# A change to a kernel

A Trainium2 kernel in raw Bass. Each change is traced through the code before it is run; then its result is given, and at the end why.

## The inputs

From the reference program:

~~~python
D_MODEL = 1024
BATCH = 1
SEQ = 512
DEPTH = 2
GLA_HEADS = 4
GLA_DK = 64
GLA_DV = 128
GLA_RANK = 16
GLA_TAU = 16.0
GLA_CHUNK = 64
DIFF_HEADS = 4
DIFF_DH = 64
DIFF_DV = 2 * DIFF_DH
Q_BLOCK = 128
A_QK = GLA_HEADS * GLA_DK
A_V = GLA_HEADS * GLA_DV
B_QK = DIFF_HEADS * 2 * DIFF_DH
B_V = DIFF_HEADS * DIFF_DV
EVEN_IN = 2 * A_QK + 2 * A_V + GLA_RANK + 2 * B_QK + B_V
EVEN_MIX = A_V + B_V
DIL_PATTERNS = ((128, 1), (512, 4), (2048, 16))
DIL_GROUPS = 3
DIL_HEADS = 4
DIL_DH = 128
ODD_IN = DIL_GROUPS * 3 * DIL_HEADS * DIL_DH
ODD_MIX = DIL_HEADS * DIL_DH
D_FF = 2816
CONV_W = 3
EPS = 1e-6
N_EVEN = (DEPTH + 1) // 2
N_ODD = DEPTH // 2
GRID_W = 64
CTX_LEN = 256
HEAD_DIM = 64
ATTN_WIDTH = D_MODEL // 2
N_Q_HEADS = ATTN_WIDTH // HEAD_DIM
N_KV_HEADS = 2
Q_GROUP = N_Q_HEADS // N_KV_HEADS
KV_WIDTH = N_KV_HEADS * HEAD_DIM
ATTN_SCALE = HEAD_DIM ** -0.5
ROPE_THETA = 10000.0
POOL_WINDOWS = (2, 4, 8, 16)
POOL_WIDTH = D_MODEL - ATTN_WIDTH
CHUNK = 128
N_MOD = 9
def setup_inputs(seed=0):
    out = dict(first_inputs(seed))
    for name, value in second_inputs(seed + 1).items():
        if name != "x":
            out[name + "_2"] = value
    return out
def setup_inputs(seed=0):
    import zlib
    import numpy as np
    out = dict(_drawn_inputs(seed))
    spreads = {}
    factors = {'norm_ffn': 2.999,
     'ev_b_a': 2.961,
     'ev_gla_gain': 6.311,
     'ev_dq_gain': 4.566,
     'ev_dk_gain': 4.969,
     'ev_lq1': 6.184,
     'ev_lk1': 8.0,
     'ev_diff_gain': 4.793,
     'od_q_gain': 8.0,
     'od_k_gain': 8.0,
     'ffn_conv_b': 6.192,
     'ctx_2': 8.0,
     'c_ctx_2': 4.253,
     'b_mod_2': 5.589,
     'norm_g_2': 3.245,
     'qk_norm_g_2': 8.0,
     'pool_scale_2': 8.0,
     'v_norm_g_2': 21.575,
     'b_sp_2': 31.081,
     'ev_lq2': 8.0,
     'ev_lk2': 8.0}
    for name, (base, spread) in spreads.items():
        noise = np.random.default_rng([zlib.crc32(name.encode()), seed]).standard_normal(out[name].shape)
        drawn = base * np.exp(spread * noise) if base else spread * noise
        out[name] = __import__('jax').numpy.asarray(drawn.astype(out[name].dtype))
    for name, factor in factors.items():
        out[name] = (out[name] * factor).astype(out[name].dtype)
    return out
~~~

## The kernel

This version passes the check below. Parts that the changes do not touch are left out, as marked.

~~~python
from contextlib import ExitStack
import numpy as np
import concourse.bass as bass
from concourse import mybir
F32 = mybir.dt.float32
F32R = mybir.dt.float32r
U32 = mybir.dt.uint32
ALU = mybir.AluOpType
ACT = mybir.ActivationFunctionType
AX_X = mybir.AxisListType.X
P = 128
D = 1024
DC = D // P
S = 512
TT = S // P
CTX = 256
FF = 2816
FC = FF // P
SLAB = 2048
# ... lines 20 to 37 left out
HALVED = {"cffn0": ("even_out", 0, "conv0"), "mix1": ("conv0", 30, "odd_in0"), "cffn1": ("odd_out", 0, "conv1"),
          "m01": ("ffn00", 30, "a_in"), "m02": ("a_out", 0, "ffn01"), "m10": ("ffn01", 30, "ffn10"),
          "m11": ("ffn10", 30, "c_in"), "m12": ("c_out", 0, "ffn11")}
EXTRA = {}
for _name, (_last, _i, _next) in HALVED.items():
    assert PLAN[_next][0] == PLAN[_last][0] + _i + 4
# ... lines 44 to 54 stand in the diff
    SQ_AT[_name], SUM_AT[_name], STAT_AT[_name] = _a, _b, _c
    _a, _b, _c = _a + len(SUMS[_name]), _b + len(SUMS[_name]) - 1, _c + (2 if _name in HALVED else 1)
HALVED_ROUNDS = {NORM_ROUND[n] for n in HALVED}
HALVED_AT = {NORM_ROUND[n]: HALVED[n][:2] for n in HALVED}
# ... lines 59 to 65 left out
def written(r, c, first_half=False):
    return ROUND[r] + c + 1 + (4 if r in HALVED_ROUNDS and c >= 4 and not first_half else 0)
# ... lines 68 to 74 stand in the diff
    _n += _k
PC = {}
_n = 0
for _name, _k in [("eps", 1), ("norm_mix", 16), ("norm_ffn", 16), ("conv_w", 2 * 3 * 2 * FC), ("conv_b", 2 * 2 * FC),
# ... lines 79 to 90 left out
SM_MAX, SM_SUM = 8, 12
# ... lines 92 to 98 left out
def build(nc, stream, mod_stream, c_rows, params, xT, ctxT, keep, k_even, k_odd, k_a, w_a2, pool_w, w_spT, b_sp, out):
    def ts(i, n):
        return bass.ts(i, n)
    with ExitStack() as es:
        def sb(name, shape, dt=F32):
            return es.enter_context(nc.sbuf_tensor(name, shape, dt))
        def sem(name):
            return es.enter_context(nc.semaphore(name))
        x = sb("x", [P, DC, S])
        h_hi = sb("h_hi", [P, DC, S], F32R)
        h_lo = sb("h_lo", [P, DC, S], F32R)
# ... lines 110 to 115 left out
        rstd = sb("rstd", [P, 2, S])
# ... lines 117 to 124 left out
        crow = sb("crow", [P, 2, D])
# ... lines 126 to 130 left out
        def scope(tensors):
            made = []
            with ExitStack() as own:
# ... lines 134 to 145 stand in the diff
            ("aq", [P, 2, S]), ("ak", [P, 2, S]), ("sag", [P, 4, S]), ("bq", [P, 4, S]), ("bk", [P, 4, S]),
            ("av", [P, TT, S]), ("bv", [P, TT, S]), ("arT", [16, S]), ("wa2", [16, 256]), ("ke", [P, NEVEN]),
# ... lines 148 to 158 left out
        _, hc_hi, hc_lo = scope([("below_hc", [P, 26 * S + 224]), ("hc_hi", [P, DC, CTX], F32R),
                                 ("hc_lo", [P, DC, CTX], F32R)])
        u, vt, wsp, bsp, sv, vss = scope([
# ... lines 162 to 169 left out
        whi_done = sem("whi_done")
        wlo_done = sem("wlo_done")
        wlo_pool_done = sem("wlo_pool_done")
        slab_done = sem("slab_done")
        half_done = sem("half_done")
        stg_ready = sem("stg_ready")
# ... lines 176 to 182 stand in the diff
        sum_done = sem("sum_done")
# ... lines 184 to 189 stand in the diff
        act_step = sem("act_step")
        pool_step = sem("pool_step")
# ... lines 192 to 194 left out
        ctx_loaded = sem("ctx_loaded")
        mod_loaded = [sem("mod_loaded0"), sem("mod_loaded1")]
        mod_col = sem("mod_col")
        crow_loaded = sem("crow_loaded")
# ... lines 199 to 202 left out
        def att_sems(n):
            return {k: sem(f"{n}_{k}") for k in ("scores", "negmax", "probs", "weights", "turned", "copied", "mixed",
                                                 "taken")}
        def hn_sems(n):
            return {k: sem(f"{n}_{k}") for k in ("sq", "stat", "rstd", "out")}
# ... lines 208 to 219 left out
        cmix = {k: sem(f"cmix_{k}") for k in ("ss", "rs", "v", "mixed", "sv")}
        DIFF_U = [(hd, t) for hd in range(4) for t in range(TT)]
        ODD_U = [(hh, r) for hh in range(2) for r in range(4)]
        A_U = [(hd, t) for hd in range(8) for t in range(TT)]
        def slab_of(name, i=0):
            return PLAN[name][0] + i
# ... lines 226 to 232 stand in the diff
            return xhi[:, EXTRA[s]] if s in EXTRA else whi[:, s % 2]
        def w_lo(s):
            return xlo[:, EXTRA[s]] if s in EXTRA else wlo[:, s % 2]
        nf, nmx = PC["norm_ffn"], PC["norm_mix"]
        PLAIN = {"mix0": nmx, "cffn0": nf, "mix1": nmx + 8, "cffn1": nf + 8}
        ADAPTED = {"ctx0": (0, 0, 1), "ctx1": (1, 24, 1), "m00": (2, 0, 0), "m01": (3, 24, 0), "m02": (4, 48, 0),
                   "m10": (5, 72, 0), "m11": (6, 96, 0), "m12": (7, 120, 0)}
        def norm_scale(norm, c):
            if norm in PLAIN:
                return par[:, PLAIN[norm] + c:PLAIN[norm] + c + 1]
            return modA[:, ADAPTED[norm][0], c:c + 1]
        def norm_shift(norm, c):
            if norm in PLAIN:
                return None
            _, k, w = ADAPTED[norm]
            return modT[:, k + c, w:w + 1]
        def projections_taken(e, name):
            end = PLAN[name][0] + PLAN[name][1]
            e.wait_ge(whi_done, end + 2)
            e.wait_ge(wlo_done, end + 2)
# ... lines 253 to 259 stand in the diff
                sp.wait_ge(wlo_done, s - 1)
                sp.wait_ge(wlo_pool_done, s - 1)
                sp.dma_start(raw[:, slot, :], at).then_inc(raw_loaded[slot], 16)
# ... lines 263 to 271 left out
            sp.wait_ge(stg_ready, SPLIT["conv1"][0] + 1)
            sp.dma_start(cx[:], ctxT.rearrange("(c p) t -> p c t", p=P)).then_inc(ctx_loaded, 16)
            loads(first, NSLAB)
            for c in range(DC):
                sp.wait_ge(x_written, written(("ffn11", 2), c))
                sp.dma_start(out[c * P:(c + 1) * P, :], x[:, c, :]).then_inc(stored, 16)
            sp.wait_ge(stored, 16 * DC)
        @block.tensor
        def _(pe):
            mm = nc.tensor.matmul
            def slab_split(s):
                pe.wait_ge(whi_done, s + 1)
                pe.wait_ge(wlo_done, s + 1)
                pe.wait_ge(wlo_pool_done, s + 1)
# ... lines 286 to 291 left out
            def half_out(s, kc, K, js, a_hi, a_lo, at):
                h, lo = w_hi(s), w_lo(s)
                for j in js:
                    w = slice(kc * 256 + j * P, kc * 256 + (j + 1) * P)
                    last = three(acc[s % 2][j][:, at:at + HS], h[:, w], lo[:, w], a_hi[:, kc, at:at + HS],
                                 a_lo[:, kc, at:at + HS], kc == 0, kc == K - 1)
                return last
            def unit_ready(norm, u):
                pe.wait_ge(hi_done, SPLIT[norm][0] + u + 1)
                pe.wait_ge(lo_done, SPLIT[norm][0] + u + 1)
            def stat(norm, k):
                cnt = len(SUMS[norm]) - 1
                a, b = (0, TOKENS[norm]) if norm not in HALVED else (k * HS, k * HS + HS)
                pe.wait_ge(sum_done, SUM_AT[norm] + (7 if norm in HALVED and k == 0 else cnt))
                if STAT_AT[norm]:
                    pe.wait_ge(rstd_ready, STAT_AT[norm])
                mm(aux[0][:, a:b], mean_of[D], ss[:, a:b], start=True, stop=True).then_inc(stat_done, 1)
# ... lines 309 to 314 stand in the diff
                    unit_ready(norm, kc)
                    for i in range(2):
                        half_out(n0 + i, kc, DC, js[i], h_hi, h_lo, 0)
                    if norm in HALVED and kc == 4:
                        stat(norm, 1)
                for i in range(2):
# ... lines 321 to 324 left out
                    last.then_inc(slab_done, 1)
# ... lines 326 to 345 left out
            def slab_out(s, slot, a_hi, a_lo, K, T, js=(0, 1), split0=None):
                slab_split(s)
                for kc in range(K):
                    if split0 is not None:
                        pe.wait_ge(hi_done, split0 + kc + 1)
                        pe.wait_ge(lo_done, split0 + kc + 1)
                    for j in js:
                        o = acc[slot][j][:, 0:T]
                        hi, lo = w_tile(whi, slot, kc, j), w_tile(wlo, slot, kc, j)
                        mm(o, hi, a_hi[:, kc, 0:T], start=(kc == 0), stop=False)
                        mm(o, hi, a_lo[:, kc, 0:T], start=False, stop=False)
                        last = mm(o, lo, a_hi[:, kc, 0:T], start=False, stop=(kc == K - 1))
                last.then_inc(slab_done, 1)
            def slab_tokens(s, slot, tiles, col0=0, ncol=256):
                slab_split(s)
                for i, tok in enumerate(tiles):
                    o = acc[slot][i // 2][:, 256 * (i % 2):256 * (i % 2) + ncol]
                    for kc in range(DC):
                        w_h = whi[:, slot, kc * 256 + col0:kc * 256 + col0 + ncol]
                        w_l = wlo[:, slot, kc * 256 + col0:kc * 256 + col0 + ncol]
                        a_h, a_l = h_hi[:, kc, tok], h_lo[:, kc, tok]
                        mm(o, a_h, w_h, start=(kc == 0), stop=False)
                        mm(o, a_l, w_h, start=False, stop=False)
                        last = mm(o, a_h, w_l, start=False, stop=(kc == DC - 1))
                last.then_inc(slab_done, 1)
            def slabs(s0, n, a_hi, a_lo, K, T, split0=None):
                peel = min(2, n) if split0 is not None else 0
                for i in range(peel):
                    slab_out(s0 + i, (s0 + i) % 2, a_hi, a_lo, K, T, split0=split0 if i == 0 else None)
                if (n - peel) // 2 > 1:
                    with pe.Fori(0, (n - peel) // 2) as i:
                        for j in range(2):
                            s = s0 + peel + j
                            slab_out(s + 2 * i, s % 2, a_hi, a_lo, K, T)
                    rest = s0 + peel + (n - peel) // 2 * 2
                else:
# ... lines 382 to 388 stand in the diff
                if middle:
                    stat(middle, 0)
                slabs(s + 2, 6, h_hi, h_lo, DC, T)
                slabs(s + 8, 8, h_hi, h_lo, DC, T)
# ... lines 393 to 402 stand in the diff
                for i in tiles:
                    n = HN[name][0] + i
                    pe.wait_ge(hn["sq"], n + 1)
                    mm(aux[n % 2][:, 0:T], mean_of[width], sq[:, n % 2, 0:T], start=True, stop=True)\
                        .then_inc(hn["stat"], 1)
# ... lines 408 to 444 left out
            toks = [slice(t * P, (t + 1) * P) for t in range(TT)]
# ... lines 446 to 523 left out
            for ps in range(2):
# ... lines 525 to 551 left out
                        last = mm(o, v, oWT[:, n % 2, b * P:(b + 1) * P], start=(b == 0), stop=(b == 5))
                    return last
# ... lines 554 to 564 stand in the diff
            head_stats("a", [0, 1], 64)
            slot = (s + 2) % 2
            slab_split(s + 2)
# ... lines 568 to 579 left out
            last.then_inc(slab_done, 1)
            pe.wait_ge(stage_loaded, 80)
# ... lines 582 to 636 left out
            pe.wait_ge(stg_ready, SPLIT["a"][0] + 8)
            halved("m02", h_hi, h_lo, DC, SPLIT["a"][0])
            ffn("ffn01", S, lead=2)
            last_halved("ffn01", "m10")
# ... lines 641 to 650 stand in the diff
                if g >= 2:
                    pe.wait_ge(cmix["sv"], g - 1)
                for t in range(TT):
                    last = mm(aux[2 + g % 2][:, t * P:(t + 1) * P], vt[:, t, g * P:(g + 1) * P], wsp[:, g, :],
                              start=True, stop=True)
                last.then_inc(cmix["mixed"], 1)
# ... lines 657 to 660 left out
        def _(act):
# ... lines 662 to 667 left out
            def split_next(s, i2=0):
                if s + 2 < NSLAB:
                    act.wait_ge(raw_loaded[s % 2], 16 * ((s + 2) // 2 + 1) + 8 * i2)
                    act.wait_ge(slab_done, s + 1 + i2)
                    A(whi[:, s % 2, :], raw[:, s % 2, :], ACT.Copy).then_inc(whi_done, 1)
            def square(norm, k):
                c, a, b = SUMS[norm][k]
                x_ready(act, norm, c, first_half=(a == 0 and b == HS and norm in HALVED))
                if k == 0:
                    if STAT_AT[norm]:
                        act.wait_ge(stat_done, STAT_AT[norm])
                    dst = ss[:, a:b]
                else:
                    if k >= 3:
                        act.wait_ge(sum_done, SUM_AT[norm] + k - 2)
                    dst = sq[:, k % 2, a:b]
                A(dst, res[TOKENS[norm]][:, c, a:b], ACT.Square).then_inc(sq_ready, 1)
            def split_extra(s):
                act.wait_ge(raw_loaded[s % 2], 16 * (s // 2 + 1))
                A(w_hi(s), raw[:, s % 2, :], ACT.Copy).then_inc(whi_done, 1)
# ... lines 688 to 694 left out
            def inverse(name, k=0):
                a, b = (0, TOKENS[name]) if name not in HALVED else (k * HS, k * HS + HS)
                act.wait_ge(stat_done, STAT_AT[name] + k + 1)
                if hn_count[0]:
                    act.wait_ge(hn["out"], hn_count[0])
                r = rstd[:, RSTD_SLOT[name], a:b]
                inv_rms(aux[0][:, a:b], r, r).then_inc(rstd_ready, 1)
            def unit_hi(norm, u):
                c, a, b = UNITS[norm][u]
                n = SPLIT[norm][0] + u
                act.wait_ge(stg_ready, n + 1)
                shift = norm_shift(norm, c)
                if shift is None:
                    A(h_hi[:, c, a:b], stgh[:, u % 4, :], ACT.Copy).then_inc(hi_done, 1)
                else:
                    A(h_hi[:, c, a:b], stgh[:, u % 4, :], ACT.Identity, bias=shift).then_inc(hi_done, 1)
            def halved(norm, then=None):
                s0 = slab_of(*HALVED[norm][:2])
                for i in range(2):
# ... lines 714 to 724 stand in the diff
                for u in range(4):
                    unit_hi(norm, u)
                square(norm, 10)
# ... lines 728 to 739 left out
            def head_square(n, src, T=S):
                if n >= 2:
                    act.wait_ge(hn["stat"], n - 1)
                A(sq[:, n % 2, 0:T], src, ACT.Square).then_inc(hn["sq"], 1)
            def head_inverse(n, T=S):
                act.wait_ge(hn["stat"], n + 1)
# ... lines 746 to 749 left out
            def head_step(name, i, s, srcs):
# ... lines 751 to 754 left out
                act.wait_ge(whi_done, s + 3)
# ... lines 756 to 770 left out
            def mod_load(m, used, i2, per):
                act.wait_ge(mod_col, used + 2 * i2)
                if isinstance(i2, int):
                    src = mod_stream[m]
# ... lines 775 to 781 stand in the diff
                    g, v = acc[slot][0][:, 0:T], acc[slot][1][:, 0:T]
# ... lines 783 to 786 left out
                    act.wait_ge(slab_done, s + 1 + i2)
                    if kind == "conv":
                        wc = PC["conv_w"] + layer * 3 * 2 * FC
                        bc = PC["conv_b"] + layer * 2 * FC
                        act.wait_ge(stg_ready, n - 1 + i2)
                        A(cg[:, b, 0:T], g, ACT.Identity, scale=par[:, bass.ds(wc + 2 * 2 * FC + c + i2, 1)],
                          bias=par[:, bass.ds(bc + c + i2, 1)]).then_inc(center_done, 1)
                        A(cv[:, b, 0:T], v, ACT.Identity, scale=par[:, bass.ds(wc + 2 * 2 * FC + FC + c + i2, 1)],
                          bias=par[:, bass.ds(bc + FC + c + i2, 1)]).then_inc(center_done, 1)
                    else:
                        act.wait_ge(stg_ready, n - 1 + i2)
                        A(sg[:, b, 0:T], g, ACT.Silu).then_inc(silu_done, 1)
# ... lines 799 to 801 left out
                    if kind == "conv":
                        act.wait_ge(tap_done, 4 * (CONV_CH[name] + c) + 2 + 4 * i2)
                        A(sg[:, b, 0:T], cg[:, b, 0:T], ACT.Silu).then_inc(silu_done, 1)
# ... lines 805 to 808 left out
                def up(s, c0, cnt, slot_mid, between=None):
# ... lines 810 to 815 left out
                    with act.Fori(0, (cnt - tail) // 2 - 1) as i:
                        for j in range(2):
                            chunk(s + 2 + j, (s + j) % 2, c0 + 2 + j, 2 * i, n0 + c0 + 2 + j,
                                  mid_hi[:, slot_mid, bass.ds(2 * i + 2 + j, 1), 0:T])
                    for j in range(cnt - tail, cnt):
# ... lines 821 to 839 stand in the diff
                    if n >= n0 + 2:
                        act.wait_ge(sems["weights"], n - 1)
                    b = n % 2
                    for c in range(ncomp):
                        w = width(n)
                        last = A(p_ap[:, b, c * S:c * S + w], flat[b][:, c * S:c * S + w], ACT.Exp, scale=scale,
                                 bias=small[:, SM_MAX + 2 * b + c:SM_MAX + 2 * b + c + 1],
# ... lines 847 to 859 left out
            def take(name, i, dst, w=S):
                s = slab_of(name, i)
                act.wait_ge(slab_done, s + 1)
                if dst is not None:
                    A(dst, acc[s % 2][0][0:dst.shape[0], 0:w], ACT.Copy)
# ... lines 865 to 873 stand in the diff
            for b in range(2):
                act.wait_ge(raw_loaded[b], 16)
                A(whi[:, b, :], raw[:, b, :], ACT.Copy).then_inc(whi_done, 1)
            load_ln_exp()
# ... lines 878 to 883 stand in the diff
            for i in range(2):
                s = slab_of("even_in", 3 + i)
                act.wait_ge(slab_done, s + 1)
# ... lines 887 to 889 left out
            act.wait_ge(crow_loaded, 16)
            A(crow[:], crow[:], ACT.Silu).then_inc(crow_ready, 1)
# ... lines 892 to 897 left out
            def gla_pair(p):
# ... lines 899 to 903 left out
                A(kk[:, p, :], gt[:, 1, :], ACT.Ln, bias=ones[:, 0:1]).then_inc(gla["abs"], 1)
# ... lines 905 to 939 left out
            act.wait_ge(slab_done, slab_of("odd_in0"))
            act.dma_start(ko[:], k_odd).then_inc(stage_loaded, 16)
            for ps in range(2):
# ... lines 943 to 949 left out
                for g in range(3):
                    s = slab_of(nm, 6 + g)
                    act.wait_ge(slab_done, s + 1)
# ... lines 953 to 957 left out
                attention(sem_odd, 8 * ps, 8 * ps + 8, lambda n: 768, 1, 128.0 ** -0.5, oP, oWT)
# ... lines 959 to 984 stand in the diff
            act.dma_start(ka[:], k_a).then_inc(stage_loaded, 16)
# ... lines 986 to 988 left out
            act.dma_start(wpool[:], pool_w.rearrange("g p n -> p g n")).then_inc(stage_loaded, 16)
            act.wait_ge(ctx_normed, 8)
            for c in range(4):
                A(hc_hi[:, c, :], cx[:, c, :], ACT.Copy).then_inc(hc_hi_done, 1)
            take("a_in", 2, kall[:, CTX:])
            head_step("a", 4, slab_of("a_in", 2), [kall[:, CTX:]])
            for c in range(4, 8):
                A(hc_hi[:, c, :], cx[:, c, :], ACT.Copy).then_inc(hc_hi_done, 1)
# ... lines 997 to 999 left out
            act.wait_ge(slab_done, slab_of("ctx_kv") + 1)
# ... lines 1001 to 1006 left out
            for j in range(8):
                split_hi(SPLIT["a"][0] + j, h_hi[:, j, :])
            halved("m02", ACT.Silu)
            ffn("ffn01", "swiglu", S, 0)
            halved("m10", ACT.Silu)
            ffn("ffn10", "swiglu", S, 0)
            halved("m11", ACT.Gelu_apprx_tanh)
# ... lines 1014 to 1034 stand in the diff
                act.wait_ge(cmix["ss"], t + 1)
            link(A(vss[:, 4:8], vss[:, 0:4], ACT.Ln, scale=1.0 / D, bias=par[:, PC["eps"]:PC["eps"] + 1]))
            A(vss[:, 8:12], vss[:, 4:8], ACT.Exp, scale=-0.5).then_inc(cmix["rs"], 1)
# ... lines 1038 to 1043 stand in the diff
            ffn("ffn11", "swiglu", S, 0)
            last_round(slab_of("ffn11", 30))
        @block.vector
        def _(dve):
# ... lines 1048 to 1054 left out
            def split_next(s, i2=0):
                if s + 2 < NSLAB:
                    dve.wait_ge(whi_done, s + 3 + i2)
                    dve.wait_ge(slab_done, s + 1 + i2)
                    V.tensor_tensor(wlo[:, s % 2, 0:WD], raw[:, s % 2, 0:WD], whi[:, s % 2, 0:WD].bitcast(F32),
                                    ALU.subtract).then_inc(wlo_done, 1)
# ... lines 1061 to 1064 left out
            def split_extra(s):
                dve.wait_ge(whi_done, s + 1)
                V.tensor_tensor(w_lo(s)[:, 0:WD], raw[:, s % 2, 0:WD], w_hi(s)[:, 0:WD].bitcast(F32),
                                ALU.subtract).then_inc(wlo_done, 1)
# ... lines 1069 to 1095 left out
            def units(norm):
                cnt = len(UNITS[norm])
                for u in range(cnt):
                    unit_y(norm, u)
                    if u:
                        unit_lo(norm, u - 1)
                unit_lo(norm, cnt - 1)
            def residual_half(s, r, gate, first_half, order):
                if first_half:
                    dve.wait_ge(half_done, order)
                else:
                    dve.wait_ge(slab_done, s + 1)
# ... lines 1108 to 1120 left out
            def halved(norm, gate):
                r, s0 = NORM_ROUND[norm], slab_of(*HALVED[norm][:2])
                halves = 2 * list(HALVED).index(norm)
                for i in range(2):
                    residual((s0, i), r, S, gate)
# ... lines 1126 to 1137 stand in the diff
                unit_lo(norm, 0)
                unit_y(norm, 2)
# ... lines 1140 to 1179 left out
            def mod_bias(name):
                cm, m0, per, q0 = MOD[name]
                n = per * (FC - cm)
                dve.wait_ge(mod_col, q0 + 2 * (FC - cm))
# ... lines 1184 to 1187 left out
            def adapt(norms, halves):
                for n, ly, j, w in norms:
                    k = 72 * ly + 8 * (3 * j + 1)
                    g = par[:, PC["norm_g"] + 24 * ly + 8 * j:PC["norm_g"] + 24 * ly + 8 * j + 8]
                    V.scalar_tensor_tensor(out=modA[:, n, :], in0=modT[:, k:k + 8, w], scalar=1.0, in1=g, op0=ALU.add,
                                           op1=ALU.mult).then_inc(small_ready, 1)
                for n, ly, j, w in halves:
                    k = 72 * ly + 8 * (3 * j + 2)
                    V.tensor_scalar(gates[:, n, :], modT[:, k:k + 8, w], 1.0 if j == 1 else 0.5, None, ALU.mult)\
# ... lines 1197 to 1203 stand in the diff
                    g, v = acc[slot][0], acc[slot][1]
                    if kind == "conv":
                        wc = PC["conv_w"] + layer * 3 * 2 * FC
                        k0 = CONV_CH[name] + c
                        for h, (buf, ps) in enumerate(((cg, g), (cv, v))):
                            dve.wait_ge(center_done, 2 * k0 + h + 1 + 2 * i2)
                            for tap, sh in ((1, 1), (0, 2)):
                                if sh == 2:
                                    dve.wait_ge(tap_done, 4 * k0 + 2 * h + 1 + 4 * i2)
                                V.scalar_tensor_tensor(
                                    out=buf[:, b, sh:T], in0=ps[:, 0:T - sh],
                                    scalar=par[:, bass.ds(wc + tap * 2 * FC + h * FC + c + i2, 1)],
                                    in1=buf[:, b, sh:T], op0=ALU.mult, op1=ALU.add).then_inc(tap_done, 1)
# ... lines 1217 to 1224 left out
                    V.tensor_tensor(stg[:, b, 0:T], sg[:, b, 0:T], right, ALU.mult).then_inc(stg_ready, 1)
# ... lines 1226 to 1237 left out
                        for j in range(2):
                            chunk(s + 2 + j, (s + j) % 2, c0 + 2 + j, 2 * i, n0 + c0 + 2 + j)
# ... lines 1240 to 1245 stand in the diff
                up(s0 + 20, 16, 6)
                round_(s0 + 26, 1)
                if name in MOD:
# ... lines 1249 to 1261 stand in the diff
                V.scalar_tensor_tensor(out=dst, in0=src, scalar=gain, in1=rstd[:, n % 2, 0:T], op0=ALU.mult,
                                       op1=ALU.mult).then_inc(hn["out"], 1)
# ... lines 1264 to 1266 left out
            def attention(sems, n0, end, ncomp, scale, p_ap, w_ap, nblocks, after):
                def negmax(n):
# ... lines 1269 to 1279 left out
                    V.tensor_scalar(small[:, SM_MAX + 2 * b:SM_MAX + 2 * b + ncomp], small[:, 40:40 + ncomp], -scale, None,
                                    ALU.mult).then_inc(sems["negmax"], 1)
# ... lines 1282 to 1435 left out
            for ps in range(2):
# ... lines 1437 to 1455 left out
                if ps == 0:
                    dve.wait_ge(stage_loaded, 48)
# ... lines 1458 to 1471 left out
            def before_last_round():
# ... lines 1473 to 1481 stand in the diff
                    link(V.scalar_tensor_tensor(out=cx[:, c, :], in0=cx[:, c, :], scalar=norm_scale("ctx1", c),
# ... lines 1483 to 1490 stand in the diff
            halved("m01", 1)
            def a_out(i):
                t_ = qa[:, i, :] if i < 4 else kall[:, CTX:]
                g = qn if i < 4 else qn + 1
                head_out("a", i, t_, par[:, g:g + 1], t_)
            def rotary(i):
# ... lines 1497 to 1502 left out
                V.tensor_tensor(t_, rot[:, 0, :], rot[:, 1, :], ALU.add).then_inc(rope["done"], 1)
# ... lines 1504 to 1542 left out
            for g in range(4):
# ... lines 1544 to 1546 left out
                V.tensor_scalar(stg[:, (n0 + 4 + g) % 2, :], acc[g // 2][g % 2][:], par[:, pc:pc + 1], None,
                                ALU.mult).then_inc(stg_ready, 1)
            halved("m02", 2)
            ffn("ffn01", "swiglu", S, 0, 3,
                early=lambda: adapt([(5, 1, 0, 0), (6, 1, 1, 0)], [(4, 1, 0, 0), (5, 1, 1, 0)]))
            halved("m10", 3)
            ffn("ffn10", "swiglu", S, 0, 4, early=lambda: adapt([(7, 1, 2, 0)], [(6, 1, 2, 0)]))
            halved("m11", 4)
            for i in range(8):
# ... lines 1556 to 1565 stand in the diff
                dve.wait_ge(cmix["mixed"], g + 1)
                src = aux[2 + g % 2][:].rearrange("p (t n) -> p t n", n=P)
                V.scalar_tensor_tensor(out=sv[:, g % 2, :].rearrange("p (t n) -> p t n", n=P), in0=src,
                                       scalar=par[:, vn + g:vn + g + 1],
                                       in1=bsp[:, g:g + 1, :].to_broadcast([P, TT, P]), op0=ALU.mult, op1=ALU.add)\
                    .then_inc(cmix["sv"], 1)
                dve.wait_ge(cmix["sv"], g + 1)
                stg_free(n0 + g)
                V.tensor_tensor(stg[:, (n0 + g) % 2, :], sv[:, g % 2, :], u[:, g, :], ALU.mult).then_inc(stg_ready, 1)
# ... lines 1575 to 1578 left out
        def _(pool):
# ... lines 1580 to 1592 left out
            def split_extra(s):
                pool.wait_ge(whi_done, s + 1)
                G.tensor_tensor(w_lo(s)[:, WD:], raw[:, s % 2, WD:], w_hi(s)[:, WD:].bitcast(F32), ALU.subtract)\
                    .then_inc(wlo_pool_done, 1)
# ... lines 1597 to 1614 left out
            def split_h(name, T=S, first=0, count=8):
# ... lines 1616 to 1620 left out
            def ffn(name, T):
                s0, n0 = slab_of(name), SPLIT[name][0]
                def up(s, c0, cnt, slot_mid):
                    with pool.Fori(0, cnt // 2) as i:
                        for j in range(2):
                            split_w((s + j) % 2, s + j + 3 + 2 * i, s + j + 1 + 2 * i)
                            pool.wait_ge(hi_done, n0 + c0 + j + 1 + 2 * i)
                            G.tensor_tensor(mid_lo[:, slot_mid, bass.ds(2 * i + j, 1), 0:T],
                                            stg[:, (n0 + c0 + j) % 2, 0:T].unsqueeze(1),
                                            mid_hi[:, slot_mid, bass.ds(2 * i + j, 1), 0:T].bitcast(F32),
                                            ALU.subtract).then_inc(lo_done, 1)
                up(s0, 0, 8, 0)
                up(s0 + 8, 8, 8, 1)
                splits(s0 + 16, 4)
                up(s0 + 20, 16, 6, 0)
                splits(s0 + 26, 4)
                splits(s0 + 30, 4)
# ... lines 1638 to 1691 left out
def wide(w, at, n):
    return [slab(w, [(at + 256 * i, at + 256 * i + 256)]) for i in range(n)]
def weight_stream(i):
# ... lines 1695 to 1713 left out
    s += [slab(wa, pair[0:4]), slab(wa, pair[4:8])] + wide(wa, 512, 1) + wide(wa, 768, 2)
    s += wide(wa, 512, 1)
    woa = g["w_out_a_2"][0]
# ... lines 1717 to 1723 stand in the diff
def modulation_stream(w_mod):
    w = np.asarray(w_mod).reshape(2, D, N_MOD * DC, P).transpose(0, 2, 3, 1)
# ... lines 1726 to 1808 left out
~~~

## The check

Each version is built for the chip and then run in the instruction-level simulator with its race detector on. The run must end, and the outputs must be finite and agree with the reference within bounds. A version can fail by a data race, a semaphore race, a deadlock, NaN or inf, wrong values, a read of memory that it has not written, or a refusal by the build. The simulator fills memory that was never written with NaN and refuses most reads of bytes that still belong to an earlier tile.

## Change 1, to the kernel above

~~~diff
--- before.py
+++ after.py
@@ -44,11 +44,15 @@
     for _j in range(2):
         EXTRA[PLAN[_next][0] + _j] = _j
 HS = S // 2
+PAD_MID = 456
 RSTD_SLOT = {n: 1 if n == "m00" else 0 for n in NORM}
 TOKENS = {n: CTX if n in ("ctx0", "ctx1") else S for n in NORM}
 SUMS = {n: [(c, 0, S) for c in range(4)] + [(c, a, a + HS) for a in (0, HS) for c in range(4, 8)] if n in HALVED
         else [(c, 0, TOKENS[n]) for c in range(8)] for n in NORM}
 UNITS = {n: [(c, a, a + HS) for a in range(0, TOKENS[n], HS) for c in range(8)] for n in NORM}
+UNITS["m00"] = UNITS["m00"][8:] + UNITS["m00"][:8]
+def m00_units_at(k):
+    return range(2 * k, 2 * k + 2) if k < 4 else range(k + 4, k + 5)
 SQ_AT, SUM_AT, STAT_AT = {}, {}, {}
 _a = _b = _c = 0
 for _name in NORM:
@@ -68,7 +72,7 @@
 SPLIT = {}
 _n = 0
 for _name, _k in [("mix0", 16), ("even", 8), ("cffn0", 16), ("conv0", FC), ("mix1", 16), ("odd", 4), ("cffn1", 16),
-                  ("conv1", FC), ("ctx0", 8), ("ctx_ffn", FC), ("m00", 16), ("ffn00", FC), ("m01", 16),
+                  ("conv1", FC), ("ctx0", 8), ("ctx_ffn", FC), ("ffn00", FC), ("m01", 16),
                   ("a", 8), ("m02", 16), ("ffn01", FC), ("m10", 16), ("ffn10", FC), ("m11", 16), ("c", 8), ("m12", 16),
                   ("ffn11", FC)]:
     SPLIT[_name] = (_n, _k)
@@ -134,12 +138,12 @@
                 for name, shape, *dt in tensors:
                     made.append(own.enter_context(nc.sbuf_tensor(name, shape, dt[0] if dt else F32)))
             return made
-        mid_hi, mid_lo, sg, cg, cv = scope([
-            ("mid_hi", [P, 2, 8, S], F32R), ("mid_lo", [P, 2, 8, S], F32R), ("sg", [P, 2, S]),
+        _, mid_hi, mid_lo, sg, cg, cv = scope([
+            ("below_mid", [P, PAD_MID]), ("mid_hi", [P, 2, 8, S], F32R), ("mid_lo", [P, 2, 8, S], F32R), ("sg", [P, 2, S]),
             ("cg", [P, 2, S]), ("cv", [P, 2, S])])
-        _, cx = scope([("below_cx", [P, 38 * S]), ("cx", [P, DC, CTX])])
+        _, cx = scope([("below_cx", [P, PAD_MID + 38 * S]), ("cx", [P, DC, CTX])])
         res = {S: x, CTX: cx}
-        _, xhi, _, xlo = scope([("below_xhi", [P, 8 * S]), ("xhi", [P, 2, SLAB], F32R), ("below_xlo", [P, 8 * S]),
+        _, xhi, _, xlo = scope([("below_xhi", [P, PAD_MID + 8 * S]), ("xhi", [P, 2, SLAB], F32R), ("below_xlo", [P, 8 * S]),
                                 ("xlo", [P, 2, SLAB], F32R)])
         stgh = stg[:].rearrange("p b (h n) -> p (b h) n", n=HS)
         (aq, ak, sag, bq, bk, av, bv, arT, wa2, ke, gt, decay, attm, gb, kk, kkT, gst) = scope([
@@ -176,7 +180,7 @@
         hi_done = sem("hi_done")
         lo_done = sem("lo_done")
         x_written = sem("x_written")
-        x_loaded = sem("x_loaded")
+        x_loaded = [sem(f"x_loaded{c}") for c in range(DC)]
         par_loaded = sem("par_loaded")
         stage_loaded = sem("stage_loaded")
         sq_ready = sem("sq_ready")
@@ -184,6 +188,9 @@
         hc_hi_done = sem("hc_hi_done")
         hc_lo_done = sem("hc_lo_done")
         ctx_normed = sem("ctx_normed")
+        m00_y = sem("m00_y")
+        m00_hi = sem("m00_hi")
+        m00_lo = sem("m00_lo")
         stat_done = sem("stat_done")
         rstd_ready = sem("rstd_ready")
         dve_step = sem("dve_step")
@@ -226,7 +233,7 @@
         def x_ready(e, norm, c, first_half=False):
             r = NORM_ROUND[norm]
             if r is None:
-                e.wait_ge(ctx_loaded if norm == "ctx0" else x_loaded, 16)
+                e.wait_ge(ctx_loaded if norm == "ctx0" else x_loaded[c], 16)
             else:
                 e.wait_ge(x_written, written(r, c, first_half))
         def w_hi(s):
@@ -253,7 +260,8 @@
         block = es.enter_context(nc.Block())
         @block.sync
         def _(sp):
-            sp.dma_start(x[:], xT.rearrange("(c p) t -> p c t", p=P)).then_inc(x_loaded, 16)
+            for c in range(DC):
+                sp.dma_start(x[:, c, :], xT[c * P:(c + 1) * P, :]).then_inc(x_loaded[c], 16)
             for s in range(2):
                 sp.dma_start(raw[:, s, :], stream[s]).then_inc(raw_loaded[s], 16)
             def load(s, slot, at):
@@ -309,6 +317,17 @@
             def first_pair(norm, js0=(0, 1)):
                 n0 = slab_of(HALVED[norm][2]) if norm in HALVED else slab_of("even_in")
                 js = (js0, (0, 1))
+                if norm not in HALVED:
+                    for at in (0, HS):
+                        for i in range(2):
+                            slab_split(n0 + i)
+                            for kc in range(DC):
+                                if i == 0:
+                                    unit_ready(norm, 8 * at // HS + kc)
+                                last = half_out(n0 + i, kc, DC, js[i], h_hi, h_lo, at)
+                            if at:
+                                last.then_inc(slab_done, 1)
+                    return
                 for i in range(2):
                     slab_split(n0 + i)
                 for kc in range(DC):
@@ -382,7 +401,7 @@
                     rest = s0 + peel
                 for s in range(rest, s0 + n):
                     slab_out(s, s % 2, a_hi, a_lo, K, T)
-            def ffn(name, T, split_h=None, lead=0, middle=None, early=None):
+            def ffn(name, T, split_h=None, lead=0, middle=None):
                 s, n0 = slab_of(name), SPLIT[name][0]
                 if not lead:
                     slabs(s, 2, h_hi, h_lo, DC, T, split0=split_h)
@@ -393,10 +412,13 @@
                 slabs(s + 16, 4, mid_hi[:, 0], mid_lo[:, 0], 8, T, split0=n0)
                 slabs(s + 20, 6, h_hi, h_lo, DC, T)
                 slabs(s + 26, 4, mid_hi[:, 1], mid_lo[:, 1], 8, T, split0=n0 + 8)
-                if early:
-                    stat(early, 0)
-            def last_round(name, T):
-                slabs(slab_of(name, 30), 4, mid_hi[:, 0], mid_lo[:, 0], 6, T, split0=SPLIT[name][0] + 16)
+            def last_round(name, T, after=None):
+                s = slab_of(name, 30)
+                for i in range(4):
+                    slab_out(s + i, (s + i) % 2, mid_hi[:, 0], mid_lo[:, 0], 6, T,
+                             split0=SPLIT[name][0] + 16 if i == 0 else None)
+                    if after and i == 0:
+                        stat(after, 0)
             def last_halved(name, norm):
                 halved(norm, mid_hi[:, 0], mid_lo[:, 0], 6, SPLIT[name][0] + 16)
             def head_stats(name, tiles, width, T=S):
@@ -554,11 +576,12 @@
                 pe.wait_ge(masks_ready, 3)
                 attention(sem_odd, 8 * ps, 8 * ps + 8, odd_scores, lambda n: 6, oW, odd_mix)
             halved("cffn1", h_hi, h_lo, 4, SPLIT["odd"][0])
-            ffn("conv1", S, lead=2, early="ctx0")
-            last_round("conv1", S)
+            ffn("conv1", S, lead=2)
+            last_round("conv1", S, after="ctx0")
             ffn("ctx_ffn", CTX, split_h=SPLIT["ctx0"][0], middle="m00")
             last_round("ctx_ffn", CTX)
-            unit_ready("m00", 15)
+            pe.wait_ge(m00_hi, 16)
+            pe.wait_ge(m00_lo, 16)
             ffn("ffn00", S, middle="ctx1")
             last_halved("ffn00", "m01")
             s = slab_of("a_in")
@@ -641,10 +664,10 @@
             ffn("ffn10", S, lead=2)
             last_halved("ffn10", "m11")
             s = slab_of("c_in")
-            for i in range(2, 4):
+            for i in range(2, 6):
+                slab_tokens(s + i, (s + i) % 2, toks)
+            for i in (6, 7):
                 slab_out(s + i, (s + i) % 2, h_hi, h_lo, DC, S)
-            for i in range(4):
-                slab_tokens(s + 4 + i, (s + 4 + i) % 2, toks)
             pe.wait_ge(cmix["v"], TT)
             pe.wait_ge(stage_loaded, 112)
             for g in range(8):
@@ -714,11 +737,13 @@
                     split_next(s0 + i)
                     square(norm, 2 * i)
                     square(norm, 2 * i + 1)
-                for i in range(2):
-                    split_extra(s0 + 4 + i)
+                split_extra(s0 + 4)
                 load_ln_exp()
-                for k in range(4, 8):
-                    square(norm, k)
+                square(norm, 4)
+                square(norm, 5)
+                split_extra(s0 + 5)
+                square(norm, 6)
+                square(norm, 7)
                 inverse(norm, 0)
                 square(norm, 8)
                 square(norm, 9)
@@ -775,7 +800,7 @@
                 else:
                     src = mod_stream[bass.ds(m + per * i2, 1), :, :].rearrange("a p n -> (a p) n")
                 act.dma_start(mraw[:, m % 2], src).then_inc(mod_loaded[m % 2], 16)
-            def ffn(name, kind, T, layer, middle=None, early=None):
+            def ffn(name, kind, T, layer, middle=None, early=None, each=None):
                 s0, n0 = slab_of(name), SPLIT[name][0]
                 def chunk(s, slot, c, i2, n, dst):
                     b = n % 2
@@ -821,19 +846,25 @@
                         chunk(s + j, (s + j) % 2, c0 + j, 0, n0 + c0 + j, mid_hi[:, slot_mid, j, 0:T])
                 up(s0, 0, 8, 0, middle)
                 up(s0 + 8, 8, 8, 1)
-                for s in range(s0 + 16, s0 + 20):
-                    split_next(s)
+                for i in range(4):
+                    split_next(s0 + 16 + i)
+                    if each:
+                        each(i)
                 up(s0 + 20, 16, 6, 0)
-                for s in range(s0 + 26, s0 + 30):
-                    split_next(s)
+                for i in range(4):
+                    split_next(s0 + 26 + i)
+                    if each:
+                        each(4 + i)
                 if early:
                     early()
-            def last_round(s0, norm=None):
+            def last_round(s0, norm=None, each=None):
                 for i in range(4):
                     split_next(s0 + i)
                     if norm:
                         square(norm, 2 * i)
                         square(norm, 2 * i + 1)
+                    if each:
+                        each(8 + i)
             def attention(sems, n0, end, width, ncomp, scale, p_ap, wt_ap):
                 def expo(n):
                     act.wait_ge(sems["negmax"], n + 1)
@@ -865,9 +896,6 @@
                 split_next(s)
             act.dma_start(par[:], params).then_inc(par_loaded, 16)
             act.dma_start(kp[:], keep).then_inc(par_loaded, 16)
-            act.dma_start(crow[:].rearrange("p w n -> p (w n)"), c_rows).then_inc(crow_loaded, 16)
-            act.dma_start(ke[:], k_even).then_inc(stage_loaded, 16)
-            act.dma_start(wa2[:], w_a2).then_inc(stage_loaded, 16)
             act.wait_ge(par_loaded, 32)
             for k in range(8):
                 square("mix0", k)
@@ -878,6 +906,9 @@
             inverse("mix0")
             for k in range(16):
                 unit_hi("mix0", k)
+            act.dma_start(crow[:].rearrange("p w n -> p (w n)"), c_rows).then_inc(crow_loaded, 16)
+            act.dma_start(ke[:], k_even).then_inc(stage_loaded, 16)
+            act.dma_start(wa2[:], w_a2).then_inc(stage_loaded, 16)
             take("even_in", 0, arT[:])
             take("even_in", 1, aq[:, 0, :])
             take("even_in", 2, ak[:, 0, :])
@@ -959,26 +990,35 @@
             for j in range(4):
                 split_hi(SPLIT["odd"][0] + j, h_hi[:, j, :])
             halved("cffn1", ACT.Silu)
-            def ctx_in():
+            def ctx_squares():
                 for k in range(8):
                     square("ctx0", k)
                 load_ln_exp()
-                inverse("ctx0")
-                for u in range(8):
-                    unit_hi("ctx0", u)
-            ffn("conv1", "conv", S, 1, early=ctx_in)
-            last_round(slab_of("conv1", 30), "m00")
+            ffn("conv1", "conv", S, 1, early=ctx_squares)
+            split_next(slab_of("conv1", 30))
+            inverse("ctx0")
+            square("m00", 0)
+            square("m00", 1)
+            for k in range(8):
+                unit_hi("ctx0", k)
+            for i in range(1, 4):
+                split_next(slab_of("conv1", 30 + i))
+                square("m00", 2 * i)
+                square("m00", 2 * i + 1)
             def m00_inverse():
                 load_ln_exp()
                 inverse("m00")
-            def m00_units():
-                for u in range(16):
-                    unit_hi("m00", u)
+            def m00_units(k):
+                for u in m00_units_at(k):
+                    c, a, b = UNITS["m00"][u]
+                    act.wait_ge(m00_y, u + 1)
+                    A(h_hi[:, c, a:b], stgh[:, 1 + 2 * (u % 2), :], ACT.Identity, bias=norm_shift("m00", c))\
+                        .then_inc(m00_hi, 1)
             def ctx1_inverse():
                 load_ln_exp()
                 inverse("ctx1")
-            ffn("ctx_ffn", "swiglu", CTX, 0, middle=m00_inverse, early=m00_units)
-            last_round(slab_of("ctx_ffn", 30), "ctx1")
+            ffn("ctx_ffn", "swiglu", CTX, 0, middle=m00_inverse, each=m00_units)
+            last_round(slab_of("ctx_ffn", 30), "ctx1", each=m00_units)
             ffn("ffn00", "swiglu", S, 0, middle=ctx1_inverse)
             halved("m01")
             act.wait_ge(slab_done, slab_of("a_in"))
@@ -1014,21 +1054,23 @@
             act.wait_ge(slab_done, slab_of("c_in"))
             act.dma_start(wsp[:], w_spT.rearrange("g q p -> q g p")).then_inc(stage_loaded, 16)
             act.dma_start(bsp[:], b_sp).then_inc(stage_loaded, 16)
-            for i in range(4):
-                s = slab_of("c_in", i)
+            def c_u(i):
+                s = slab_of("c_in", i if i < 2 else i + 4)
                 act.wait_ge(slab_done, s + 1)
                 for j in range(2):
                     A(u[:, 2 * i + j, :], acc[s % 2][j][:], ACT.Gelu_apprx_tanh)
                 split_next(s)
+            c_u(0)
+            c_u(1)
             for i in range(4):
-                s = slab_of("c_in", 4 + i)
+                s = slab_of("c_in", 2 + i)
                 act.wait_ge(slab_done, s + 1)
                 for j in range(2):
                     A(vt[:, 2 * j:2 * j + 2, 256 * i:256 * i + 256],
                       acc[s % 2][j][:].rearrange("p (t n) -> p t n", n=256), ACT.Gelu_apprx_tanh)
                 split_next(s)
             load_ln_exp()
-            act.wait_ge(whi_done, slab_of("c_out") + 2)
+            act.wait_ge(whi_done, slab_of("c_in", 5) + 3)
             for t in range(TT):
                 A(sv[:].rearrange("p b n -> p (b n)"), vt[:, t, :], ACT.Square, accum_out=vss[:, t:t + 1])\
                     .then_inc(cmix["ss"], 1)
@@ -1038,6 +1080,8 @@
             act.wait_ge(cmix["rs"], 1)
             for t in range(2):
                 A(vt[:, t, :], vt[:, t, :], ACT.Copy, scale=vss[:, 8 + t:9 + t]).then_inc(cmix["v"], 1)
+            c_u(2)
+            c_u(3)
             for j in range(8):
                 split_hi(SPLIT["c"][0] + j, h_hi[:, j, :])
             halved("m12", ACT.Silu)
@@ -1126,12 +1170,12 @@
                     if i:
                         add_square(norm, 2)
                     add_square(norm, 2 * i + 1)
-                for i in range(2):
-                    split_extra(s0 + 4 + i)
+                split_extra(s0 + 4)
                 for i in (2, 3):
                     residual_half(s0 + i, r, gate, True, halves + i - 1)
                     add_square(norm, 2 * i)
                     add_square(norm, 2 * i + 1)
+                split_extra(s0 + 5)
                 residual_half(s0 + 2, r, gate, False, None)
                 unit_y(norm, 0)
                 unit_y(norm, 1)
@@ -1197,7 +1241,7 @@
                         .then_inc(small_ready, 1)
                 adapted[0] += len(norms) + len(halves)
                 dve.wait_ge(small_ready, 1 + adapted[0])
-            def ffn(name, kind, T, layer, gate, middle=None, early=None):
+            def ffn(name, kind, T, layer, gate, middle=None, early=None, each=None):
                 s0, n0 = slab_of(name), SPLIT[name][0]
                 def chunk(s, slot, c, i2, n):
                     b = n % 2
@@ -1240,6 +1284,8 @@
                 def round_(s, r):
                     for i in range(4):
                         residual((s, i), (name, r), T, gate)
+                        if each:
+                            each(4 * r + i)
                 up(s0, 0, 8, middle)
                 up(s0 + 8, 8, 8)
                 round_(s0 + 16, 0)
@@ -1249,13 +1295,15 @@
                     mod_bias(name)
                 if early:
                     early()
-            def last_round(name, T, gate, norm=None):
+            def last_round(name, T, gate, norm=None, each=None):
                 for i in range(4):
                     residual((slab_of(name, 30), i), (name, 2), T, gate)
                     if norm:
                         if i:
                             add_square(norm, 2 * i)
                         add_square(norm, 2 * i + 1)
+                    if each:
+                        each(8 + i)
             def head_out(name, i, src, gain, dst, T=S):
                 n = HN[name][0] + i
                 dve.wait_ge(hn["rstd"], n + 1)
@@ -1473,9 +1521,26 @@
                 adapt([(0, 0, 0, 1), (1, 0, 1, 1), (2, 0, 0, 0), (3, 0, 1, 0)], [(0, 0, 0, 1), (1, 0, 0, 0)])
                 for k in range(1, 8):
                     add_square("ctx0", k)
-                units("ctx0")
+            def ctx_units(k):
+                if k == 8:
+                    units("ctx0")
             ffn("conv1", "conv", S, 1, None, early=before_last_round)
-            last_round("conv1", S, None, "m00")
+            last_round("conv1", S, None, "m00", each=ctx_units)
+            def m00_units(k):
+                for u in m00_units_at(k):
+                    c, a, b = UNITS["m00"][u]
+                    y = stgh[:, 1 + 2 * (u % 2), :]
+                    dve.wait_ge(rstd_ready, STAT_AT["m00"] + 1)
+                    if u >= 2:
+                        dve.wait_ge(m00_hi, u - 1)
+                        dve.wait_ge(m00_lo, u - 1)
+                    V.scalar_tensor_tensor(out=y, in0=x[:, c, a:b], scalar=norm_scale("m00", c),
+                                           in1=rstd[:, RSTD_SLOT["m00"], a:b], op0=ALU.mult, op1=ALU.mult)\
+                        .then_inc(m00_y, 1)
+                    dve.wait_ge(m00_hi, u + 1)
+                    V.scalar_tensor_tensor(out=h_lo[:, c, a:b], in0=y, scalar=norm_shift("m00", c),
+                                           in1=h_hi[:, c, a:b].bitcast(F32), op0=ALU.add, op1=ALU.subtract)\
+                        .then_inc(m00_lo, 1)
             def ctx1_norm():
                 dve.wait_ge(rstd_ready, STAT_AT["ctx1"] + 1)
                 for c in range(8):
@@ -1483,8 +1548,8 @@
                                                 in1=rstd[:, RSTD_SLOT["ctx1"], 0:CTX], op0=ALU.mult, op1=ALU.mult))
                     V.tensor_scalar(cx[:, c, :], cx[:, c, :], norm_shift("ctx1", c), None, ALU.add)\
                         .then_inc(ctx_normed, 1)
-            ffn("ctx_ffn", "swiglu", CTX, 0, 0, early=lambda: units("m00"))
-            last_round("ctx_ffn", CTX, 0, "ctx1")
+            ffn("ctx_ffn", "swiglu", CTX, 0, 0, each=m00_units)
+            last_round("ctx_ffn", CTX, 0, "ctx1", each=m00_units)
             qn = PC["qkn"]
             ffn("ffn00", "swiglu", S, 0, 1, middle=ctx1_norm,
                 early=lambda: adapt([(4, 0, 2, 0)], [(2, 0, 1, 0), (3, 0, 2, 0)]))
@@ -1556,10 +1621,12 @@
                 s = slab_of("c_in", i)
                 dve.wait_ge(whi_done, s + 3)
                 split_next(s)
+                if i == 5:
+                    dve.wait_ge(cmix["rs"], 1)
+                    for t in range(2, TT):
+                        V.tensor_scalar(vt[:, t, :], vt[:, t, :], vss[:, 8 + t:9 + t], None, ALU.mult)\
+                            .then_inc(cmix["v"], 1)
             dve.wait_ge(stage_loaded, 112)
-            dve.wait_ge(cmix["rs"], 1)
-            for t in range(2, TT):
-                V.tensor_scalar(vt[:, t, :], vt[:, t, :], vss[:, 8 + t:9 + t], None, ALU.mult).then_inc(cmix["v"], 1)
             vn = PC["v_norm"]
             n0 = SPLIT["c"][0]
             for g in range(8):
@@ -1717,7 +1784,8 @@
     s += wide(np.concatenate([woa[a:b] for a, b in pair] + [woa[512:]]), 0, 4)
     s += ffn_slabs(w13[0, 1], w2[0, 1])
     s += ffn_slabs(w13[1, 0], w2[1, 0])
-    s += wide(g["w_in_c_2"][0], 0, 8) + wide(g["w_out_c_2"][0], 0, 4)
+    wc = g["w_in_c_2"][0]
+    s += wide(wc, 0, 2) + wide(wc, 1024, 4) + wide(wc, 512, 2) + wide(g["w_out_c_2"][0], 0, 4)
     s += ffn_slabs(w13[1, 1], w2[1, 1])
     assert len(s) == NSLAB
     return np.stack(s)
~~~

### Trace

1. The hunks in order.
   - PAD_MID = 456; `UNITS["m00"]` reordered; `m00_units_at`; "m00" leaves SPLIT.
   - `below_mid` is put under mid_hi, mid_lo, sg, cg, cv; cx, xhi and xlo rise by the same 456 floats.
   - `x_loaded` becomes eight semaphores; m00_y, m00_hi and m00_lo are new; x is loaded in eight DMAs.
   - `first_pair` gets a branch for even_in; `stat("ctx0", 0)` moves into conv1's last round; PE waits on m00_hi/m00_lo.
   - c_in slabs: 0–1 u, 2–5 vt, 6–7 u.
   - `split_extra` calls are interleaved with squares on ACT and DVE.
   - ACT and DVE get `each` hooks; crow, ke and wa2 DMAs move later; ctx0 units move into conv1's last round.
   - c_in's `c_u`, the rs scaling in DVE's split loop, and the stream order of `wc`.

2. x loading. Each chunk c has its own semaphore, one DMA gives 16, and `x_ready` waits `x_loaded[c], 16`. Each chunk's waiter counts only its own DMA, so no other increment can meet the wait.

3. even_in's new branch. It runs slab 0 then slab 1 over columns 0:256, then both over 256:512. Each group writes `acc[s % 2][j][:, at:at+HS]` with start at kc == 0. Does the second start in a bank spoil the first half? It clears has_written bits over the bank and leaves data, as the Trainium skill's PSUM page states, and the first half's group is already finished. slab_done is incremented once per slab, in order, only when at is 256. Units 0–7 then 8–15 are waited with `8 * at // HS + kc`. This closes.

4. ctx0. PE: `slab_out` of conv1 slab 30, then stat. ACT: eight squares in `early`, `split_next` on slab 30, inverse, m00 squares 0 and 1, then units. DVE: residual 0, `add_square(m00, 1)`, then `each(8)`, which is `units("ctx0")`. DVE's add needs ACT's m00 square 1, which ACT issues before its units and after DVE's residual 0. The order has no cycle. h is written while PE's conv1 last round reads only mid.

5. m00 units. y goes to stgh index 1 or 3, the upper halves of stg slots 0 and 1; ctx_ffn has T = 256 and writes `stg[:, b, 0:T]`, the lower halves. Disjoint.
   - Trip k = 0 takes units 0, 1; k = 3 takes 6, 7; k = 4 takes 8; k = 11 takes 15. All sixteen are made.
   - Units 0–7 are now tokens 256:512, which ctx_ffn does not read. Units 8–15 overwrite tokens 0:256, first after `split_next(s0+26)` on ACT, which waits slab_done s0+27; slabs s0+20..25, the last readers of h, are done.
   - DVE's second op waits m00_hi u+1, and reuse of y waits m00_hi and m00_lo at u−1, which is unit u−2 complete. PE waits 16 of both. Closed.

6. split_extra order. ACT: extra 4, squares 4–5, extra 5, squares 6–7. DVE: extra 4, adds 4–7, extra 5. DVE's add of square 7 needs ACT, whose extra 5 waits only for raw_loaded. whi_done still rises in slab order. No cycle in the printed lines.

7. c_in order. The stream gives columns 0:512, 1024:2048, 512:1024, matching u[0:4], vt, u[4:8]. ACT waits `slab_of("c_in", 5) + 3`, its own split of c_in slab 7. DVE waits rs at i = 5 after its split; the squares behind rs need vt from slabs 2–5 only. DVE's i = 6, 7 wait for ACT's `c_u(2)` and `c_u(3)`, issued after vt is scaled. No deadlock.

8. The pad, in floats from the scope's base, with S = 512.
   - mid_hi was 0..16S and is 456..16S+456.
   - xhi was 8S..16S and is 8S+456..16S+456; its second half, `xhi[:, 1]`, ends at 8192+456 = 8648.
   - xlo was 24S..32S and rises likewise. cx starts at 38S+456, just above cv's end, so this family stays consistent among itself.

   The c scope has no pad: `u, vt, wsp, bsp, sv, vss = scope([` unpacks exactly six. Its shape lines are left out, but the uses fix the first two. u is indexed 0..7 with S columns each, 8S. vt is TT × 1024, 8S. In that order wsp begins at 16S = 8192.

9. Question: does wsp now lie on live bytes? `xhi[:, 1]` covers 6600..8648, so wsp's first 456 floats, 8192..8648, are its columns 1592..2047. Before the change xhi ended at 8192 exactly, where wsp starts.

   Who reads them? HALVED has `"m11": ("ffn10", 30, "c_in")`, so EXTRA puts c_in slab 1 into `xhi[:, 1]`, and `w_hi(s)` returns it. `half_out` reads `h[:, kc*256 + j*P : ...]`; columns from 1592 are part of kc = 6 and all of kc = 7.

   Who writes? ACT: `act.wait_ge(slab_done, slab_of("c_in"))`, then `act.dma_start(wsp[:], ...)`. That count says the slabs before c_in are finished, ffn10's last included. It does not say c_in slab 1 is: that needs slab_of("c_in") + 2.

10. Could another wait order it? Just before on ACT is `halved("m11", ...)`. Its tail is left out, but its printed part issues the units; PE's kc = 7 of the second token half needs unit 15's hi from ACT (`unit_ready`). So PE's last reads of `xhi[:, 1]` come after ACT's unit work, and ACT may go straight on to the DMA. The first printed wait on c_in slab completion is in `c_u(0)`, after the DMA is issued, and it covers slab 0; `c_u(1)` covers slab 1. Nothing printed holds the DMA behind PE's reads. Engines run independently and need a semaphore, as the Trainium skill's architecture page says. If the DMA lands first, slab 1 also multiplies by w_sp bytes.

11. Neighbours under the pad. u ends at 8S, below xhi. vt's first write follows slab_done for c_in slab 2, after both extras. bsp begins at 18S, above xhi's end. In c_out, xhi is refilled only after ACT's split_hi of all eight c units, so the mixing matmuls on wsp are finished there. The odd and a scopes have ko, ka and wpool loads; their layouts are left out and are not judged.

12. Weighing: the m00 rework and c_in reorder close. The unchanged wsp load now overlaps the raised xhi by 1824 bytes per partition, with no wait against c_in slab 1's matmuls. The missing order holds on every schedule, so the race detector should report a write against a PE read before values matter. The remaining doubt is in the left-out shapes of the c scope and the tail of ACT's `halved`. The forecast is a data race.

Verdict before the run: it fails with a data race (chance of passing: 27 in 100).

### Result

The version failed with a data race.

~~~text
RaceCondition: Single-core race (core 0)
WRITE(wsp) without proper synchronization with prior op READ(xhi) which is PE instruction #14606, but this WRITE is only synchronized with PE instructions through #14586. The current op is SDMA packets on HWDGE queue of Activation (qActDynamicHW) engines 0,1,2,3,4,5,6,7,8,9,10,11,12,13,14,15 (#152 on engine 0).
Prior Instruction I-12344 :  PE Matmult out=[dt.float32@banks0_set:[[1024, 128], [1, 256]]] in=[dt.float32r@h_lo_set+3072:[[4096, 128], [1, 256]], dt.float32r@xhi_set+3584:[[4096, 128], [1, 128]]] start_tensor_calc=False stop_tensor_calc=False tile_size=(128, 128) tile_position=(0, 0) 
Current Instruction I-18769 : ACT DMACopy wait:S[slab_done]>=253 out=[dt.float32@wsp_set:[[1024, 128], [128, 8], [1, 128]]] in=[dt.float32@w_spT_set:[[128, 128], [16384, 8], [1, 128]]] queue=qActDynamicHW mode=Copy oob_is_err=True cce_op=AluOpType.bypass single_packet=False ant_dge_precooked=True  update:S[stage_loaded]+=16
~~~

## Trying a fix

Step 9 found this. The bound 253 is `slab_of("c_in")`; PE #14606 reads kc = 6, j = 0 at xhi+3584: columns 1536 to 1663 of `xhi[:, 1]`, reaching past 1592 into wsp. The load must wait for 255, both extra slabs finished.

~~~diff
--- before.py
+++ after.py
@@ -1052,5 +1052,5 @@
             ffn("ffn10", "swiglu", S, 0)
             halved("m11", ACT.Gelu_apprx_tanh)
-            act.wait_ge(slab_done, slab_of("c_in"))
+            act.wait_ge(slab_done, slab_of("c_in") + 2)
             act.dma_start(wsp[:], w_spT.rearrange("g q p -> q g p")).then_inc(stage_loaded, 16)
             act.dma_start(bsp[:], b_sp).then_inc(stage_loaded, 16)
~~~

At 255 the last matmul of c_in slab 1 has finished, so every read of `xhi[:, 1]` precedes the wsp load. Slabs 0 and 1 likely need nothing that ACT issues after `halved("m11", ...)`, so no cycle appears; counts and space totals are unchanged. The similar waits before ko and ka come earlier in the program and were not reported. What remains is a fault hidden in the reordered c_in tail or its values. Chance of passing: 83 in 100.

The patched version passed the check.

The passing run confirms that the order at 255 answers the reported race; the patched version was not run on a chip. The patch cures the fault. It also holds bsp, which lies above xhi, and `c_u(0)` until c_in slab 1 ends. "every read of `xhi[:, 1]` precedes the wsp load" is false: ffn11 slab 1 reads its refill later. "likely need nothing" guessed at left-out lines.

## Why change 1 failed

The deciding rule comes from the Trainium skill's architecture page: engines run in parallel and are ordered only through semaphores. Before the change xhi ended where wsp began, so the early load met no live weights; the address alone protected these lines, and the pad took that away. A chip has the same hazard; whether bytes land early is not run.

The trace in hindsight. Steps 8 to 10 decided it, and the message names the pair they reached. The recount agrees: 8192 − 6600 = 1592, and 456 × 4 = 1824 bytes.

Step 10 is false in "its printed part issues the units": the printed loop `for u in range(4):` issues units 0 to 3 only, and unit 15 falls in left-out lines. The finding does not depend on it.

Step 8's wsp start rested on shapes of u and vt inferred from their uses; their order in the c scope is printed in the unpacking. The message settles that overlap, and that nothing in `halved`'s left-out tail orders the DMA behind the reported read. Step 6's closing rested partly on left-out lines. The trace named no second fault, and the patched version's run showed none.

To carry over. When a pad shifts one scope that overlays another, recompute the moved tensors' new ranges against each overlaid tensor. For every new overlap, check that accesses to the shared bytes are ordered wherever one of them writes, including loads the diff leaves unchanged.
